# A change to a kernel

A Trainium2 kernel in Tile for eight cores. Each change is traced through the code before it is run; then its result is given, and at the end why.

## The inputs

From the reference program:

~~~python
D_MODEL = 1024
BATCH = 1
SEQ = 1024
DEPTH = 2
N_A = DEPTH // 2
N_B = DEPTH - N_A
HEAD_DIM = 64
MIX_WIDTH = D_MODEL
MEM_LEN = 256
MEM_HEADS = 4
MEM_WIDTH = MEM_HEADS * HEAD_DIM
MAIN_WIDTH = MIX_WIDTH - MEM_WIDTH
POOL_WINDOWS = (2, 4, 8, 16)
POOL_GROUPS = len(POOL_WINDOWS)
POOL_GROUP_DIM = MAIN_WIDTH // POOL_GROUPS
SWA_Q_HEADS = MAIN_WIDTH // HEAD_DIM
SWA_KV_HEADS = 4
SWA_GROUP = SWA_Q_HEADS // SWA_KV_HEADS
KV_WIDTH = 2 * SWA_KV_HEADS * HEAD_DIM
MEM_KV_WIDTH = 2 * MEM_WIDTH
WINDOW = 128
BLOCK = 128
D_FF = 4 * D_MODEL
EPS = 1e-6
kernel_name = "yoco_pool_swa_sink_hybrid"
_drawn_inputs = setup_float32
def setup_float32(seed: int = 0) -> dict:
    key = jax.random.key(0)
    ks = jax.random.split(key, 20)
    f32 = jnp.float32
    def nrm(k, shape, scale):
        return jax.random.normal(k, shape, f32) * scale
    def gain(k, shape):
        return 1.0 + 0.02 * jax.random.normal(k, shape, f32)
    return {
        "x": nrm(ks[0], (BATCH, SEQ, D_MODEL), 1.0),
        "mem": nrm(ks[1], (BATCH, MEM_LEN, D_MODEL), 1.0),
        "norm_mix": gain(ks[2], (DEPTH, D_MODEL)),
        "w_in": nrm(ks[3], (DEPTH, D_MODEL, MIX_WIDTH), D_MODEL ** -0.5),
        "pool_w": nrm(ks[4], (N_A, POOL_GROUPS, POOL_GROUP_DIM, POOL_GROUP_DIM), POOL_GROUP_DIM ** -0.5),
        "pool_scale": gain(ks[5], (N_A, MAIN_WIDTH)),
        "kv_norm": gain(ks[6], (D_MODEL,)),
        "w_kv": nrm(ks[7], (D_MODEL, KV_WIDTH), D_MODEL ** -0.5),
        "k_norm": gain(ks[8], (HEAD_DIM,)),
        "q_norm": gain(ks[9], (N_B, HEAD_DIM)),
        "sinks": nrm(ks[10], (N_B, SWA_Q_HEADS), 0.5),
        "mem_norm": gain(ks[11], (DEPTH, D_MODEL)),
        "w_mem_kv": nrm(ks[12], (DEPTH, D_MODEL, MEM_KV_WIDTH), D_MODEL ** -0.5),
        "mem_q_norm": gain(ks[13], (DEPTH, HEAD_DIM)),
        "mem_k_norm": gain(ks[14], (DEPTH, HEAD_DIM)),
        "w_out": nrm(ks[15], (DEPTH, MIX_WIDTH, D_MODEL), MIX_WIDTH ** -0.5),
        "norm_mlp": gain(ks[16], (DEPTH, D_MODEL)),
        "w_up": nrm(ks[17], (DEPTH, D_MODEL, D_FF), D_MODEL ** -0.5),
        "w_down": nrm(ks[18], (DEPTH, D_FF, D_MODEL), D_FF ** -0.5),
    }
def setup_float32(seed=0):
    import zlib
    import numpy as np
    out = dict(_drawn_inputs(seed))
    spreads = {}
    factors = {'norm_mix': 3.985,
     'pool_scale': 4.198,
     'kv_norm': 8.0,
     'k_norm': 8.0,
     'q_norm': 8.0,
     'sinks': 200.0,
     'mem_norm': 8.0,
     'mem_q_norm': 8.0,
     'mem_k_norm': 8.0,
     'norm_mlp': 2.696}
    for name, (base, spread) in spreads.items():
        noise = np.random.default_rng([zlib.crc32(name.encode()), seed]).standard_normal(out[name].shape)
        drawn = base * np.exp(spread * noise) if base else spread * noise
        out[name] = __import__('jax').numpy.asarray(drawn.astype(out[name].dtype))
    for name, factor in factors.items():
        out[name] = (out[name] * factor).astype(out[name].dtype)
    return out
def setup_inputs():
    return {k: jnp.asarray(v).astype(jnp.bfloat16) for k, v in setup_float32(0).items()}
~~~

## The kernel

This version passes the check below. Parts that the changes do not touch are left out, as marked.

~~~python
from contextlib import ExitStack
from concourse import bass, mybir
from concourse.libnrt import PhysicalAddress
from concourse.replica_groups import get_dma_mask_from_physical, logical_to_physical_core_id
F32 = mybir.dt.float32
F16 = mybir.dt.float16
BF = mybir.dt.bfloat16
ACT = mybir.ActivationFunctionType
OP = mybir.AluOpType
AX = mybir.AxisListType
EPS = 1e-6
NEG = -1.0e30
def input_shard_spec():
    return {
        "w_up": (None, None, "hbm"),
        "w_down": (None, "hbm", None),
        "pool_w": (None, "hbm", None, None),
        "pool_scale": (None, "hbm"),
        "sinks": (None, "hbm"),
    }
def kernel(tc, ins, outs):
    with ExitStack() as es:
        _body(tc, ins, outs, es)
def _body(tc, ins, outs, es):
    nc = tc.nc
    pe, dve, act, gp, sp = nc.tensor, nc.vector, nc.scalar, nc.gpsimd, nc.sync
    out = outs[0]
    cst = es.enter_context(tc.sbuf_pool(name="cst", bufs=1))
    wts = es.enter_context(tc.sbuf_pool(name="wts", bufs=1))
    per = es.enter_context(tc.sbuf_pool(name="per", bufs=1))
    wk = es.enter_context(tc.sbuf_pool(name="wk", bufs=2))
    ps = es.enter_context(tc.psum_pool(name="ps", bufs=2))
    def mm_ps(name):
        return ps.tile([128, 512], F32, name=name, tag="mm", bufs=4)
    def at_ps(name):
        return ps.tile([128, 512], F32, name=name, tag="at", bufs=2)
    def tr_ps(name):
        return ps.tile([128, 8, 128], F16, name=name, tag="tr", bufs=2)
# ... lines 39 to 250 stand in the diff
            for arm in tc.SwitchCoreId([mybir.EngineType.Pool], n=128):
                L = arm.logical
# ... lines 253 to 263 stand in the diff
            for arm in tc.SwitchCoreId([mybir.EngineType.Pool], n=128):
                L = arm.logical
                base, r = L - L % 8, L % 8
                tgt = logical_to_physical_core_id(base)
                pa = PhysicalAddress.from_phys(tgt)
                if r >= 2:
                    hf = r % 2
                    cc.remote_dma(gat[b][:, r // 2 - 1, 512 * hf:512 * hf + 512], src[:, 512 * hf:512 * hf + 512],
                                  remote_sem=cc.sems[i], pid=pa.pnc, routing_id=pa.rid,
                                  dma_engine_mask=get_dma_mask_from_physical(arm.pa.phys, tgt))
                if r == 0:
                    tot = sum(get_dma_mask_from_physical(logical_to_physical_core_id(base + q), tgt).bit_count()
                              for q in range(2, 8))
                    cc.wait_inc(cc.sems[i], tot, acquire=[gat[b][:]])
# ... lines 278 to 284 stand in the diff
            dve.tensor_scalar(out=xn[0:n, :], in0=src, scalar1=rs[0:n, :], scalar2=None, op0=OP.mult)
            return xn
        def transposed(xn, n, outs_):
            tp = tr_ps("tp")
            for c in range(8):
                pe.transpose(tp[:, c, 0:n], xn[0:n, 128 * c:128 * c + 128], ident[0:n, 0:n])
            for dst, g0 in outs_:
                dve.tensor_tensor(out=dst, in0=tp[:, :, 0:n], in1=gb(g0, n), op=OP.mult)
        def proj_T(dst_ps, wfn, xT, tsl):
            for c in range(8):
                pe.matmul(dst_ps, wfn(c), xT[:, c, tsl], start=(c == 0), stop=(c == 7))
        def key_norm(kps, n, col, dst):
            sq = wk.tile([128, 256], BF, name="ksq", tag="ksq")
            act.activation(out=sq[:, 0:n], in_=kps, func=ACT.Square)
            ms = at_ps("ms")
            pe.matmul(ms[:, 0:n], bdo[:], sq[:, 0:n], start=True, stop=True)
            rk = wk.tile([128, 256], F32, name="rk", tag="rk")
            rsqrt(rk[:, 0:n], ms[:, 0:n])
            for a in range(2):
                pr = slice(64 * a, 64 * a + 64)
                dve.scalar_tensor_tensor(out=dst[pr, a, :], in0=kps[pr], scalar=kg[pr, col:col + 1],
                                         in1=rk[pr, 0:n], op0=OP.mult, op1=OP.mult)
        def halves(ap):
            return ap.rearrange("p (x y) -> p x y", y=64)[:, ::3, :]
        memT = [per.tile([128, 8, 256], F16, name=f"memT{l}") for l in range(2)]
        def mem_prep():
            for c in range(2):
                xn = norm_rows(mem_sb[c][:], 128, "m")
                transposed(xn, 128, [(memT[l][:, :, 128 * c:128 * c + 128], G_MEM[l]) for l in range(2)])
        def mem_kv(l):
            kp = mm_ps("mk_ps")
            proj_T(kp[:, 0:256], lambda c: wmk[l][:, c, 0, :], memT[l], slice(0, 256))
            key_norm(kp[:, 0:256], 256, l, mkp[l])
            vp = mm_ps("mv_ps")
            for mc in range(2):
                for c in range(8):
                    pe.matmul(vp[:, 128 * mc:128 * mc + 128], memT[l][:, c, 128 * mc:128 * mc + 128],
                              wmk[l][:, c, 1, :], start=(c == 0), stop=(c == 7))
                act.copy(out=halves(mvp[l][:, mc, :]),
                         in_=vp[:, 128 * mc:128 * mc + 128].rearrange("p (a y) -> p a y", a=2))
        def q_stats(qps, dst_ps, col):
            qT = wk.tile([128, 128], F16, name="qT", tag="qT", bufs=10)
            act.copy(out=qT[:], in_=qps)
            sq = wk.tile([128, 128], BF, name="qsq", tag="qsq", bufs=4)
            act.activation(out=sq[:], in_=qps, func=ACT.Square)
            pe.matmul(dst_ps[:, col:col + 2], sq[:], hones[:], start=True, stop=True)
            return qT
        def q_rstd(st_ps, n):
            rq = wk.tile([128, 8], F32, name="rq", tag="rq", bufs=4)
            rsqrt(rq[:, 0:n], st_ps[:, 0:n])
# ... lines 335 to 349 left out
        def mem_attn(l, qT, rq, dst):
            s = at_ps("ms_ps")
            pe.matmul(s[:], qT[:], mkp[l][:].rearrange("p a m -> p (a m)"), start=True, stop=True)
            s3 = s[:].rearrange("p (a m) -> p a m", a=2)
            mx = wk.tile([128, 2], F32, name="mmx", tag="mmx")
            dve.tensor_reduce(out=mx[:], in_=s3, axis=AX.X, op=OP.max)
            nb = wk.tile([128, 2], F32, name="mnb", tag="mnb")
            dve.scalar_tensor_tensor(out=nb[:], in0=mx[:], scalar=-1.0, in1=rq, op0=OP.mult, op1=OP.mult)
            e = wk.tile([128, 2, 256], F16, name="me", tag="me")
            sm = wk.tile([128, 2], F32, name="msm", tag="msm")
            for a in range(2):
                act.activation(out=e[:, a, :], in_=s3[:, a, :], func=ACT.Exp, scale=rq[:, a:a + 1],
                               bias=nb[:, a:a + 1], accum_out=sm[:, a:a + 1])
            r = wk.tile([128, 2], F32, name="mr", tag="mr")
            dve.reciprocal(out=r[:], in_=sm[:])
            for a in range(2):
                dve.tensor_scalar(out=e[:, a, :], in0=e[:, a, :], scalar1=r[:, a:a + 1], scalar2=None, op0=OP.mult)
            pv(lambda a, c: e[:, a, 128 * c:128 * c + 128],
               lambda c, a: mvp[l][:, c, 128 * a:128 * a + 128], dst)
        def swa(b, qTs, rq, xT):
            sb = wk.tile([128, 6, 256], F32, name="sb", tag="sb", bufs=1)
            for i in range(3):
                s = at_ps("ss_ps")
                for k in range(2):
                    pe.matmul(s[:, 256 * k:256 * k + 256], qTs[i][:], kvp[b + k][:, 0:256], start=True, stop=True)
                s4 = s[:].rearrange("p (k a m) -> p a k m", k=2, a=2)
                for a in range(2):
                    h = 2 * i + a
                    dve.scalar_tensor_tensor(out=sb[:, h, :].rearrange("p (k m) -> p k m", k=2), in0=s4[:, a],
                                             scalar=rq[:, h:h + 1], in1=bias[:, h], op0=OP.mult, op1=OP.add)
            mx = wk.tile([128, 6], F32, name="smx", tag="smx")
            dve.tensor_reduce(out=mx[:], in_=sb[:], axis=AX.X, op=OP.max)
            dve.tensor_tensor(out=mx[:], in0=mx[:], in1=sinkf, op=OP.max)
            ng = wk.tile([128, 6], F32, name="sng", tag="sng")
            dve.tensor_scalar(out=ng[:], in0=mx[:], scalar1=-1.0, scalar2=None, op0=OP.mult)
            es_ = wk.tile([128, 6], F32, name="ses", tag="ses")
            dve.tensor_tensor(out=es_[:], in0=sinkf, in1=ng[:], op=OP.add)
            act.activation(out=es_[:], in_=es_[:], func=ACT.Exp)
            e = wk.tile([128, 6, 256], F16, name="se", tag="se", bufs=1)
            sm = wk.tile([128, 6], F32, name="ssm", tag="ssm")
            for h in range(6):
                act.activation(out=e[:, h, :], in_=sb[:, h, :], func=ACT.Exp, bias=ng[:, h:h + 1],
                               accum_out=sm[:, h:h + 1])
            dve.tensor_tensor(out=sm[:], in0=sm[:], in1=es_[:], op=OP.add)
            dve.reciprocal(out=sm[:], in_=sm[:])
            for h in range(6):
                dve.tensor_scalar(out=e[:, h, :], in0=e[:, h, :], scalar1=sm[:, h:h + 1], scalar2=None, op0=OP.mult)
            for i in range(3):
                pv(lambda a, c: e[:, 2 * i + a, 128 * c:128 * c + 128],
                   lambda c, a: kvp[b + c][:, 256 + 128 * a:384 + 128 * a], xT[:, i, :])
        h = [per.tile([128, 1024], F32, name=f"h{b}") for b in range(2)]
        def partial_out(b, nk, lfn, rfn, key, base):
# ... lines 402 to 416 stand in the diff
        xT_ = [per.tile([128, 8, 128], F16, name=f"xTa{b}") for b in range(2)]
        xK_ = [per.tile([128, 8, 128], F16, name=f"xTk{b}", tag=f"xk{b}") for b in range(2)]
        aT_ = [per.tile([128, 4, 128], F16, name=f"aT{b}") for b in range(2)]
        def mlp_up(l, b):
            xn = norm_rows(h[b][:], 128, "u")
            transposed(xn, 128, [(xT_[b][:], G_MLP[l])])
            for i in range(4):
# ... lines 424 to 430 stand in the diff
                dve.tensor_tensor(out=zT[b][:, 4 * i:4 * i + 4, :].rearrange("p m t -> p (m t)"),
# ... lines 432 to 438 stand in the diff
        st0 = {}
        for b in (1, 0):
            xn = norm_rows(xs[b][:], 128, "x")
            transposed(xn, 128, [(xT_[b][:], G_MIX[0])])
        xn = norm_rows(xh[:], 16, "h")
        transposed(xn, 16, [(xhT[:], G_MIX[0])])
        mem_prep()
        for b in (1, 0):
            up = mm_ps("u_ps")
            for c in range(8):
                pe.matmul(up[:, 0:384], xT_[b][:, c, :], wi[0][:, c, :], start=(c == 0), stop=(c == 7))
            act.copy(out=u[b][:], in_=up[:, 0:384])
            qp = mm_ps("q_ps")
            proj_T(qp[:, 0:128], lambda c: wq[0][:, c, :], xT_[b], slice(0, 128))
            qT = q_stats(qp[:, 0:128], qp[:, 256:264], 0)
            st0[b] = (qT, q_rstd(qp[:, 256:264], 2))
        up = mm_ps("uh_ps")
        for c in range(8):
            pe.matmul(up[0:16, 0:384], xhT[:, c, :], wi[0][:, c, :], start=(c == 0), stop=(c == 7))
        act.copy(out=uh[:], in_=up[0:16, 0:384])
        mem_kv(0)
        def pool_mix(b):
            d = mm_ps("d_ps")
            own = (pow0, pow1)[b]
            spec = ((0, 0, 0, 1), (128, 1, 0, 2), (384, 2, 1, 1))
            for col, ck, j0, nj in spec:
                dst = d[:, col:col + 128 * nj]
                pe.matmul(dst, u[b][:, 128 * ck:128 * ck + 128],
                          own[:, j0:j0 + nj, :].rearrange("p j t -> p (j t)"), start=True, stop=False)
                if b == 1:
                    pe.matmul(dst, u[0][:, 128 * ck:128 * ck + 128],
                              ppr1[:, j0:j0 + nj, :].rearrange("p j t -> p (j t)"), start=False, stop=True)
                else:
                    pe.matmul(dst, uh[:, 128 * ck:128 * ck + 128],
                              ppr0[:, j0:j0 + nj, :].rearrange("p j t -> p (j t)"), start=False, stop=True)
            dT = wk.tile([128, 4, 128], F16, name="dT", tag="dT")
            act.copy(out=dT[:].rearrange("p s t -> p (s t)"), in_=d[:])
            mx = mm_ps("mx_ps")
            for oc, ks in enumerate(((0, 1), (0, 1, 2, 3), (2, 3))):
                for i, k in enumerate(ks):
                    pe.matmul(mx[:, 128 * oc:128 * oc + 128], wb[:, k, 128 * oc:128 * oc + 128], dT[:, k, :],
                              start=(i == 0), stop=(i == len(ks) - 1))
            dve.tensor_tensor(out=aT_[b][:, 0:3, :], in0=mx[:, 0:384].rearrange("p (c t) -> p c t", c=3),
                              in1=gb(G_PS, 128, 3), op=OP.mult)
        for b in (1, 0):
            pool_mix(b)
            qT, rq = st0[b]
# ... lines 486 to 491 stand in the diff
        wkv = wts.tile([128, 8, 2, 128], BF, name="wkv", tag="wmk0")
        load_pair_cols(wkv, ins["w_kv"])
        load_wi(1)
        load_wo(1)
        load_up(1)
        for b in (1, 0):
            mlp_down(0, b, f"d_{b}")
        load_down(1)
        st1 = {}
        for b in (1, 0):
            finish_sum(b, f"d_{b}")
            xn = norm_rows(h[b][:], 128, "y")
            transposed(xn, 128, [(xK_[b][:], G_KV), (xT_[b][:], G_MIX[1])])
            kp = mm_ps("kv_ps")
            proj_T(kp[:, 0:128], lambda c: wkv[:, c, 0, :], xK_[b], slice(0, 128))
            for c in range(8):
                pe.matmul(kp[:, 128:256], xK_[b][:, c, :], wkv[:, c, 1, :], start=(c == 0), stop=(c == 7))
            dst = kvp[b + 1]
# ... lines 510 to 516 stand in the diff
            for i in range(4):
                if i < 3:
                    proj_T(qp[:, 128 * i:128 * i + 128],
                           lambda c: wi[1][:, c, 128 * i:128 * i + 128],
                           xT_[b], slice(0, 128))
                else:
                    proj_T(qp[:, 384:512], lambda c: wq[1][:, c, :], xT_[b], slice(0, 128))
                qTs.append(q_stats(qp[:, 128 * i:128 * i + 128], stp, 2 * i))
            st1[b] = (qTs, q_rstd(stp, 8))
        for b in (1, 0):
            qTs, rq = st1[b]
            mem_attn(1, qTs[3], rq[:, 6:8], aT_[b][:, 3, :])
            swa(b, qTs, rq, aT_[b])
            if b == 1:
                dve.tensor_scalar(out=bias[:, :, 0], in0=bias[:, :, 0], scalar1=fm[:], scalar2=None, op0=OP.add)
            out_proj(1, b, aT_[b], f"o_{b}", h[b][:])
        for b in (1, 0):
            finish_sum(b, f"o_{b}")
            mlp_up(1, b)
# ... lines 536 to 542 stand in the diff
                r0 = 256 * (g + 1) + 128 * b
                (sp, act)[g % 2].dma_start(out=out[0, r0:r0 + 128, :], in_=gat[b][:, g, :])
~~~

## The check

Each version is built for the chip and then run in the instruction-level simulator with its race detector on. The run must end, and the outputs must be finite and agree with the reference within bounds. A version can fail by a data race, a semaphore race, a deadlock, NaN or inf, wrong values, a read of memory that it has not written, or a refusal by the build. The simulator fills memory that was never written with NaN and refuses most reads of bytes that still belong to an earlier tile. Tile gives a tile its slot at its first write; tiles of one tag take their slots in the order in which the code first writes them, while other ready work may be reordered; a deadlock over slots is found when the kernel is built. The race detector takes semaphore waits and drains, with what follows from them, as order. Queue order serves between TensorE's matmuls and transposes, except in the row-tile case below; on another engine it does not order a compute instruction's write after an earlier compute instruction's read, whatever the distance. It also counts as data races, when nothing orders them, two engines on one PSUM bank and 32-partition quadrant, reads included; two matmuls from different row tiles of one tiling mode into one bank and quadrant; and two Pool instructions in which different Q7 cores both read or both write the same 16 partitions, the cores being counted from each operand's start partition. A wait on an engine's compute instruction covers its earlier compute instructions. Most reads of SBUF or PSUM bytes last written under another tensor's name are refused, padding included.

## Change 1, to the kernel above

~~~diff
--- before.py
+++ after.py
@@ -39,212 +39,224 @@
     pid = nc.partition_id()
     t_ = pid % 2
     g_ = pid // 2
-    recvs = {k: per.tile([128, 1024], F16, name=f"rc_{k}") for k in
-             ("o_1", "o_0", "d_1", "d_0")}
+    recvs = {(k, b, n): per.tile([128, 512], F16, name=f"rc_{k}{b}{n}") for k in "od" for b in (1, 0) for n in (0, 1)}
     kvp = [per.tile([128, 512], F16, name=f"kvp{i}") for i in range(3)]
     gat = [per.tile([128, 3, 1024], BF, name=f"gat{b}") for b in range(2)]
-    act.preload_act_table_set("natural_log_exp_and_others")
-    eps = cst.tile([128, 1], F32, name="eps")
-    gp.memset(eps[:], EPS)
-    def rsqrt(out_, ms):
-        p = out_.shape[0]
-        act.activation(out=out_, in_=ms, func=ACT.Ln, bias=eps[0:p, :])
-        act.activation(out=out_, in_=out_, func=ACT.Exp, scale=-0.5)
-    xs = [per.tile([128, 1024], BF, name=f"x{b}", tag=f"xk{b}") for b in range(2)]
-    xh = per.tile([16, 1024], BF, name="xh", tag="fin0")
-    mem_sb = [per.tile([128, 1024], BF, name=f"mem{c}", tag=f"z{c}") for c in range(2)]
-    x = ins["x"]
-    for b in (1, 0):
-        sp.dma_start(out=xs[b][:], in_=x[0, bass.ds(g_ * 256 + 128 * b, 128), :])
-    sp.dma_start(out=xh[:], in_=x[0, bass.ds((g_ * 256 + 1008) % 1024, 16), :])
-    GN = 67
-    grow = cst.tile([GN, 128], BF, name="grow")
-    gp.memset(grow[:], 0.0)
-    def row8(r, name, l=None):
-        src = ins[name][l] if l is not None else ins[name][:]
-        return src.rearrange("(c p) -> c p", p=128)
-    act.dma_start(out=grow[0:16, :], in_=ins["norm_mix"][:, :].rearrange("l (c p) -> (l c) p", p=128))
-    act.dma_start(out=grow[16:32, :], in_=ins["mem_norm"][:, :].rearrange("l (c p) -> (l c) p", p=128))
-    for i, c0 in enumerate((0, 64)):
-        act.dma_start(out=grow[57:59, c0:c0 + 64], in_=ins["mem_q_norm"][:, :])
-        act.dma_start(out=grow[59:61, c0:c0 + 64], in_=ins["mem_k_norm"][:, :])
-        act.dma_start(out=grow[61:62, c0:c0 + 64], in_=ins["q_norm"][:, :])
-        act.dma_start(out=grow[62:63, c0:c0 + 64], in_=ins["k_norm"][:].rearrange("(a c) -> a c", a=1))
-    act.dma_start(out=grow[63:66, :], in_=ins["pool_scale"][0].rearrange("(c p) -> c p", p=128))
-    act.dma_start(out=grow[32:48, :], in_=ins["norm_mlp"][:, :].rearrange("l (c p) -> (l c) p", p=128))
-    act.dma_start(out=grow[48:56, :], in_=ins["kv_norm"][:].rearrange("(c p) -> c p", p=128))
-    G_MIX, G_MEM, G_MLP, G_KV = (0, 8), (16, 24), (32, 40), 48
-    G_MQ, G_MK, G_Q, G_K, G_PS = 57, 59, 61, 62, 63
-    sink_raw = cst.tile([128, 6], BF, name="sink_raw")
-    act.dma_start(out=sink_raw[:], in_=ins["sinks"][0:1, :].to_broadcast([128, 6]))
-    wi = [wts.tile([128, 8, 384], BF, name="wi0", tag="wi"), None]
-    wq = [wts.tile([128, 8, 128], BF, name="wq0", tag="wq"), None]
-    wmk = [wts.tile([128, 8, 2, 128], BF, name="wmk0", tag="wmk0"), wts.tile([128, 8, 2, 128], BF, name="wmk1")]
-    wo = [wts.tile([128, 4, 1024], BF, name="wo0", tag="wo"), None]
-    wb = wts.tile([128, 4, 384], BF, name="wb")
-    gp.memset(wb[:], 0.0)
-    def load_wi(l):
-        v = ins["w_in"][l].rearrange("(c p) n -> p c n", p=128)
-        if l == 0:
-            sp.dma_start(out=wi[l][:], in_=v[:, :, bass.ds(t_ * 384, 384)])
-        else:
-            wi[1] = wts.tile([128, 8, 384], BF, name="wi1", tag="wi")
-            wq[1] = wts.tile([128, 8, 128], BF, name="wq1", tag="wq")
+    for q in gat:
+        dve.memset(q[:], 0.0)
+    NX = 21
+    slot = [0]
+    with tc.collective(replica_groups=[list(range(8))],
+                       shared_outs=[*[r[:] for r in recvs.values()], kvp[0][:], *[q[:] for q in gat]],
+                       sems=NX) as cc:
+        act.preload_act_table_set("natural_log_exp_and_others")
+        eps = cst.tile([128, 1], F32, name="eps")
+        gp.memset(eps[:], EPS)
+        def rsqrt(out_, ms):
+            p = out_.shape[0]
+            act.activation(out=out_, in_=ms, func=ACT.Ln, bias=eps[0:p, :])
+            act.activation(out=out_, in_=out_, func=ACT.Exp, scale=-0.5)
+        xs = [per.tile([128, 1024], BF, name=f"x{b}", tag=f"xk{b}") for b in range(2)]
+        xh = per.tile([16, 1024], BF, name="xh", tag="fin0")
+        mem_sb = [per.tile([128, 1024], BF, name=f"mem{c}", tag=f"z{c}") for c in range(2)]
+        x = ins["x"]
+        for b in (1, 0):
+            sp.dma_start(out=xs[b][:], in_=x[0, bass.ds(g_ * 256 + 128 * b, 128), :])
+        sp.dma_start(out=xh[:], in_=x[0, bass.ds((g_ * 256 + 1008) % 1024, 16), :])
+        grow = cst.tile([32, 128], BF, name="grow")
+        grow2 = cst.tile([70, 128], BF, name="grow2")
+        G_MIX, G_MEM = (0, 8), (16, 24)
+        G_MLP, G_KV, G_PS, G_MQ, G_MK, G_Q, G_K = (32, 40), 48, 56, 96, 98, 100, 101
+        act.dma_start(out=grow[0:16, :], in_=ins["norm_mix"][:, :].rearrange("l (c p) -> (l c) p", p=128))
+        act.dma_start(out=grow[16:32, :], in_=ins["mem_norm"][:, :].rearrange("l (c p) -> (l c) p", p=128))
+        gp.memset(grow2[0:64, :], 0.0)
+        gp.dma_start(out=grow2[64:66, 0:64], in_=ins["mem_q_norm"][:, :])
+        gp.dma_start(out=grow2[66:68, 0:64], in_=ins["mem_k_norm"][:, :])
+        gp.dma_start(out=grow2[68:69, 0:64], in_=ins["q_norm"][:, :])
+        gp.dma_start(out=grow2[69:70, 0:64], in_=ins["k_norm"][:].rearrange("(a c) -> a c", a=1))
+        gp.dma_start(out=grow2[24:27, :], in_=ins["pool_scale"][0].rearrange("(c p) -> c p", p=128))
+        gp.dma_start(out=grow2[0:16, :], in_=ins["norm_mlp"][:, :].rearrange("l (c p) -> (l c) p", p=128))
+        gp.dma_start(out=grow2[16:24, :], in_=ins["kv_norm"][:].rearrange("(c p) -> c p", p=128))
+        sink_raw = cst.tile([128, 6], BF, name="sink_raw")
+        gp.dma_start(out=sink_raw[:], in_=ins["sinks"][0:1, :].to_broadcast([128, 6]))
+        dve.tensor_copy(out=grow2[64:70, 64:128], in_=grow2[64:70, 0:64])
+        wi = [wts.tile([128, 8, 384], BF, name="wi0", tag="wi"), None]
+        wq = [wts.tile([128, 8, 128], BF, name="wq0", tag="wq"), None]
+        wmk = [wts.tile([128, 8, 2, 128], BF, name="wmk0", tag="wmk0"), wts.tile([128, 8, 2, 128], BF, name="wmk1")]
+        wo = [wts.tile([128, 4, 1024], BF, name="wo0", tag="wo"), None]
+        wb = wts.tile([128, 4, 384], BF, name="wb")
+        gp.memset(wb[:], 0.0)
+        inflight = []
+        ahead = [8]
+        def load(out_, in_):
+            depth = ahead[0]
+            d = sp.dma_start(out=out_, in_=in_)
+            inflight.append(d)
+            if len(inflight) > depth:
+                tc.add_manual_dep(d.ins, inflight[-1 - depth].ins.name,
+                                  mybir.DependencyInfo(mybir.DependencyClass.Sync, mybir.DependencyReason.DATA),
+                                  reason="bounded queue ahead of the exchanges")
+        def load_wi(l):
+            v = ins["w_in"][l].rearrange("(c p) n -> p c n", p=128)
+            if l == 0:
+                load(wi[l][:], v[:, :, bass.ds(t_ * 384, 384)])
+            else:
+                wi[1] = wts.tile([128, 8, 384], BF, name="wi1", tag="wi")
+                wq[1] = wts.tile([128, 8, 128], BF, name="wq1", tag="wq")
+                for i in range(3):
+                    for a in range(2):
+                        load(wi[1][:, :, 128 * i + 64 * a:128 * i + 64 * a + 64], v[:, :, bass.ds(t_ * 384 + 192 * a + 64 * i, 64)])
+            load(wq[l][:], v[:, :, bass.ds(t_ * 128 + 768, 128)])
+        def load_pair_cols(dst, src):
+            v = src.rearrange("(c p) n -> p c n", p=128)
+            for a in range(2):
+                load(dst[:, :, a, :], v[:, :, bass.ds(t_ * 128 + 256 * a, 128)])
+        def load_wo(l):
+            v = ins["w_out"][l]
+            if l == 1:
+                wo[1] = wts.tile([128, 4, 1024], BF, name="wo1", tag="wo")
+            if l == 0:
+                load(wo[l][:, 0:3, :], v[bass.ds(t_ * 384, 384), :].rearrange("(c p) n -> p c n", p=128))
+            else:
+                for a in range(2):
+                    load(wo[l][64 * a:64 * a + 64, 0:3, :], v[bass.ds(t_ * 384 + 192 * a, 192), :].rearrange("(c p) n -> p c n", p=64))
+            load(wo[l][:, 3, :], v[bass.ds(t_ * 128 + 768, 128), :])
+        wu = [[None] * 8, [None] * 8]
+        wd = [[None] * 8, [None] * 8]
+        def load_up(l):
+            v = ins["w_up"][l].rearrange("(c p) n -> p c n", p=128)
+            for i in range(8):
+                wu[l][i] = wts.tile([128, 8, 256], BF, name=f"wu{l}_{i}", tag=f"wu{i}")
+                load(wu[l][i][:], v[:, :, 256 * i:256 * i + 256])
+        def load_down(l):
+            v = ins["w_down"][l].rearrange("(i c p) n -> i p c n", p=128, c=2)
+            for i in range(8):
+                wd[l][i] = wts.tile([128, 2, 1024], BF, name=f"wd{l}_{i}", tag=f"wd{i}")
+                load(wd[l][i][:], v[i])
+        load_wi(0)
+        for c in range(2):
+            load(mem_sb[c][:], ins["mem"][0, 128 * c:128 * c + 128, :])
+        load_pair_cols(wmk[0], ins["w_mem_kv"][0])
+        pw = ins["pool_w"][0]
+        load(wb[:, 0, 0:192], pw[0, 0:128, :])
+        load(wb[0:64, 1, 0:192], pw[0, 128:192, :])
+        load(wb[64:128, 2, 192:384], pw[1, 0:64, :])
+        load(wb[:, 3, 192:384], pw[1, 64:192, :])
+        load_wo(0)
+        ahead[0] = 3
+        load_up(0)
+        load_down(0)
+        load_pair_cols(wmk[1], ins["w_mem_kv"][1])
+        ident = cst.tile([128, 128], F16, name="ident")
+        gp.memset(ident[:], 1.0)
+        gp.affine_select(out=ident[:], in_=ident[:], pattern=[[-1, 128]], compare_op=OP.is_equal, fill=0.0,
+                         base=0, channel_multiplier=1)
+        identb = cst.tile([128, 128], BF, name="identb")
+        dve.tensor_copy(out=identb[:], in_=ident[:])
+        bdo = cst.tile([128, 128], BF, name="bdo")
+        gp.memset(bdo[:], 0.0)
+        gp.memset(bdo[0:64, 0:64], 1.0 / 64)
+        gp.memset(bdo[64:128, 64:128], 1.0 / 64)
+        hones = cst.tile([128, 2], BF, name="hones")
+        gp.memset(hones[:], 0.0)
+        gp.memset(hones[0:64, 0:1], 1.0 / 64)
+        gp.memset(hones[64:128, 1:2], 1.0 / 64)
+        ids = cst.tile([128, 8], F32, name="ids")
+        gp.iota(ids[:], [[1, 8]], base=0, channel_multiplier=0, allow_small_or_imprecise_dtypes=True)
+        idf = cst.tile([128, 1], F32, name="idf")
+        dve.tensor_copy(out=idf[:], in_=ids[:, bass.ds(pid, 1)])
+        tf = cst.tile([128, 1], F32, name="tf")
+        par = cst.tile([128, 4, 2], F32, name="par")
+        gp.iota(par[:], [[0, 4], [1, 2]], base=0, channel_multiplier=0, allow_small_or_imprecise_dtypes=True)
+        dve.tensor_copy(out=tf[:], in_=par[:].rearrange("p a b -> p (a b)")[:, bass.ds(pid, 1)])
+        ng0 = cst.tile([128, 1], F32, name="ng0")
+        dve.tensor_scalar(out=ng0[:], in0=idf[:], scalar1=2.0, scalar2=None, op0=OP.is_ge)
+        fm = cst.tile([128, 1], F32, name="fm")
+        dve.tensor_scalar(out=fm[:], in0=ng0[:], scalar1=-NEG, scalar2=NEG, op0=OP.mult, op1=OP.add)
+        sfac = cst.tile([128, 1], F32, name="sfac")
+        dve.tensor_scalar(out=sfac[:], in0=tf[:], scalar1=15.0 / 16, scalar2=-1.0, op0=OP.mult, op1=OP.add)
+        wj = cst.tile([128, 2], F32, name="wj")
+        dve.tensor_scalar(out=wj[:, 0:1], in0=tf[:], scalar1=6.0, scalar2=2.0, op0=OP.mult, op1=OP.add)
+        dve.tensor_scalar(out=wj[:, 1:2], in0=tf[:], scalar1=12.0, scalar2=4.0, op0=OP.mult, op1=OP.add)
+        rwj = cst.tile([128, 2], F32, name="rwj")
+        dve.reciprocal(out=rwj[:], in_=wj[:])
+        tmp = wk.tile([128, 1536], F32, name="tmp", tag="sb", bufs=1)
+        tmps = [tmp[:, 128 * i:128 * i + 128] for i in range(12)]
+        dio = tmps[0]
+        gp.iota(dio, [[1, 128]], base=0, channel_multiplier=-1, allow_small_or_imprecise_dtypes=True)
+        tok1 = tmps[1]
+        gp.iota(tok1, [[1, 128]], base=1, channel_multiplier=0, allow_small_or_imprecise_dtypes=True)
+        pow1 = cst.tile([128, 2, 128], F16, name="pow1")
+        pow0 = cst.tile([128, 2, 128], F16, name="pow0")
+        ppr1 = cst.tile([128, 2, 128], F16, name="ppr1")
+        ppr0 = cst.tile([16, 2, 128], F16, name="ppr0")
+        ge0 = tmps[2]
+        dve.tensor_scalar(out=ge0, in0=dio, scalar1=0.0, scalar2=None, op0=OP.is_ge)
+        for j in range(2):
+            band = tmps[3 + j]
+            dve.scalar_tensor_tensor(out=band, in0=dio, scalar=wj[:, j:j + 1], in1=ge0,
+                                     op0=OP.is_lt, op1=OP.mult)
+            dve.scalar_tensor_tensor(out=pow1[:, j, :], in0=band, scalar=rwj[:, j:j + 1], in1=ident[:],
+                                     op0=OP.mult, op1=OP.subtract)
+            cnt = tmps[5 + j]
+            dve.tensor_scalar(out=cnt, in0=tok1, scalar1=wj[:, j:j + 1], scalar2=wj[:, j:j + 1],
+                              op0=OP.min, op1=OP.subtract)
+            big = cst.tile([128, 1], F32, name=f"big{j}")
+            dve.tensor_scalar(out=big[:], in0=ng0[:], scalar1=-1.0, scalar2=1.0, op0=OP.mult, op1=OP.add)
+            dve.tensor_scalar(out=cnt, in0=cnt, scalar1=big[:], scalar2=wj[:, j:j + 1], op0=OP.mult, op1=OP.add)
+            dve.reciprocal(out=cnt, in_=cnt)
+            dve.tensor_tensor(out=cnt, in0=cnt, in1=band, op=OP.mult)
+            dve.tensor_tensor(out=pow0[:, j, :], in0=cnt, in1=ident[:], op=OP.subtract)
+            wm = cst.tile([128, 2], F32, name=f"wm{j}")
+            dve.tensor_scalar(out=wm[:, 0:1], in0=wj[:, j:j + 1], scalar1=-128.0, scalar2=None, op0=OP.add)
+            dve.tensor_scalar(out=wm[:, 1:2], in0=wj[:, j:j + 1], scalar1=-16.0, scalar2=None, op0=OP.add)
+            rz = cst.tile([128, 1], F32, name=f"rz{j}")
+            dve.tensor_tensor(out=rz[:], in0=rwj[:, j:j + 1], in1=ng0[:], op=OP.mult)
+            dve.tensor_scalar(out=ppr1[:, j, :], in0=dio, scalar1=wm[:, 0:1], scalar2=rwj[:, j:j + 1],
+                              op0=OP.is_lt, op1=OP.mult)
+            dve.tensor_scalar(out=ppr0[:, j, :], in0=dio[0:16], scalar1=wm[0:16, 1:2], scalar2=rz[0:16, :],
+                              op0=OP.is_lt, op1=OP.mult)
+        bias = cst.tile([128, 6, 2, 128], F32, name="bias")
+        sink = cst.tile([128, 3, 2], F32, name="sink")
+        dve.tensor_copy(out=sink[:], in_=sink_raw[:].rearrange("p (a i) -> p i a", a=2))
+        sinkf = sink[:].rearrange("p i a -> p (i a)")
+        mkp = [per.tile([128, 2, 256], F16, name=f"mkp{l}") for l in range(2)]
+        mvp = [per.tile([128, 2, 256], F16, name=f"mvp{l}") for l in range(2)]
+        for z in (*mkp, *mvp, kvp[1], kvp[2]):
+            gp.memset(z[:], 0.0)
+        def build_bias():
+            btmp = wk.tile([128, 512], F32, name="btmp", tag="zr")
+            dist = btmp[:, 0:256].rearrange("p (k m) -> p k m", k=2)
+            gp.iota(dist, [[-128, 2], [-1, 128]], base=128, channel_multiplier=1, allow_small_or_imprecise_dtypes=True)
+            mask = btmp[:, 256:512].rearrange("p (k m) -> p k m", k=2)
+            m2 = bias[:, 0]
+            gp.tensor_scalar(out=mask, in0=dist, scalar1=0.0, scalar2=NEG, op0=OP.is_lt, op1=OP.mult)
+            gp.tensor_scalar(out=m2, in0=dist, scalar1=128.0, scalar2=NEG, op0=OP.is_ge, op1=OP.mult)
+            gp.tensor_tensor(out=mask, in0=mask, in1=m2, op=OP.add)
+            gp.tensor_scalar(out=dist, in0=dist, scalar1=sfac[:], scalar2=None, op0=OP.mult)
             for i in range(3):
                 for a in range(2):
-                    sp.dma_start(out=wi[1][:, :, 128 * i + 64 * a:128 * i + 64 * a + 64],
-                                 in_=v[:, :, bass.ds(t_ * 384 + 192 * a + 64 * i, 64)])
-        sp.dma_start(out=wq[l][:], in_=v[:, :, bass.ds(t_ * 128 + 768, 128)])
-    def load_pair_cols(dst, src):
-        v = src.rearrange("(c p) n -> p c n", p=128)
-        for a in range(2):
-            sp.dma_start(out=dst[:, :, a, :], in_=v[:, :, bass.ds(t_ * 128 + 256 * a, 128)])
-    def load_wo(l):
-        v = ins["w_out"][l]
-        if l == 1:
-            wo[1] = wts.tile([128, 4, 1024], BF, name="wo1", tag="wo")
-        if l == 0:
-            sp.dma_start(out=wo[l][:, 0:3, :],
-                         in_=v[bass.ds(t_ * 384, 384), :].rearrange("(c p) n -> p c n", p=128))
-        else:
-            for a in range(2):
-                sp.dma_start(out=wo[l][64 * a:64 * a + 64, 0:3, :],
-                             in_=v[bass.ds(t_ * 384 + 192 * a, 192), :].rearrange("(c p) n -> p c n", p=64))
-        sp.dma_start(out=wo[l][:, 3, :], in_=v[bass.ds(t_ * 128 + 768, 128), :])
-    wu = [[None] * 4, [None] * 4]
-    wd = [[None] * 4, [None] * 4]
-    def load_up(l):
-        v = ins["w_up"][l].rearrange("(c p) n -> p c n", p=128)
-        for i in range(4):
-            wu[l][i] = wts.tile([128, 8, 512], BF, name=f"wu{l}_{i}", tag=f"wu{i}")
-            sp.dma_start(out=wu[l][i][:], in_=v[:, :, 512 * i:512 * i + 512])
-    def load_down(l):
-        v = ins["w_down"][l].rearrange("(i c p) n -> i p c n", p=128, c=4)
-        for i in range(4):
-            wd[l][i] = wts.tile([128, 4, 1024], BF, name=f"wd{l}_{i}", tag=f"wd{i}")
-            sp.dma_start(out=wd[l][i][:], in_=v[i])
-    load_wi(0)
-    for c in range(2):
-        sp.dma_start(out=mem_sb[c][:], in_=ins["mem"][0, 128 * c:128 * c + 128, :])
-    load_pair_cols(wmk[0], ins["w_mem_kv"][0])
-    pw = ins["pool_w"][0]
-    sp.dma_start(out=wb[:, 0, 0:192], in_=pw[0, 0:128, :])
-    sp.dma_start(out=wb[0:64, 1, 0:192], in_=pw[0, 128:192, :])
-    sp.dma_start(out=wb[64:128, 2, 192:384], in_=pw[1, 0:64, :])
-    sp.dma_start(out=wb[:, 3, 192:384], in_=pw[1, 64:192, :])
-    load_wo(0)
-    load_up(0)
-    load_down(0)
-    load_pair_cols(wmk[1], ins["w_mem_kv"][1])
-    ident = cst.tile([128, 128], F16, name="ident")
-    gp.memset(ident[:], 1.0)
-    gp.affine_select(out=ident[:], in_=ident[:], pattern=[[-1, 128]], compare_op=OP.is_equal, fill=0.0,
-                     base=0, channel_multiplier=1)
-    identb = cst.tile([128, 128], BF, name="identb")
-    dve.tensor_copy(out=identb[:], in_=ident[:])
-    bdo = cst.tile([128, 128], BF, name="bdo")
-    gp.memset(bdo[:], 0.0)
-    gp.memset(bdo[0:64, 0:64], 1.0 / 64)
-    gp.memset(bdo[64:128, 64:128], 1.0 / 64)
-    hones = cst.tile([128, 2], BF, name="hones")
-    gp.memset(hones[:], 0.0)
-    gp.memset(hones[0:64, 0:1], 1.0 / 64)
-    gp.memset(hones[64:128, 1:2], 1.0 / 64)
-    ids = cst.tile([128, 8], F32, name="ids")
-    gp.iota(ids[:], [[1, 8]], base=0, channel_multiplier=0, allow_small_or_imprecise_dtypes=True)
-    idf = cst.tile([128, 1], F32, name="idf")
-    dve.tensor_copy(out=idf[:], in_=ids[:, bass.ds(pid, 1)])
-    tf = cst.tile([128, 1], F32, name="tf")
-    par = cst.tile([128, 4, 2], F32, name="par")
-    gp.iota(par[:], [[0, 4], [1, 2]], base=0, channel_multiplier=0, allow_small_or_imprecise_dtypes=True)
-    dve.tensor_copy(out=tf[:], in_=par[:].rearrange("p a b -> p (a b)")[:, bass.ds(pid, 1)])
-    ng0 = cst.tile([128, 1], F32, name="ng0")
-    dve.tensor_scalar(out=ng0[:], in0=idf[:], scalar1=2.0, scalar2=None, op0=OP.is_ge)
-    fm = cst.tile([128, 1], F32, name="fm")
-    dve.tensor_scalar(out=fm[:], in0=ng0[:], scalar1=-NEG, scalar2=NEG, op0=OP.mult, op1=OP.add)
-    sfac = cst.tile([128, 1], F32, name="sfac")
-    dve.tensor_scalar(out=sfac[:], in0=tf[:], scalar1=15.0 / 16, scalar2=-1.0, op0=OP.mult, op1=OP.add)
-    wj = cst.tile([128, 2], F32, name="wj")
-    dve.tensor_scalar(out=wj[:, 0:1], in0=tf[:], scalar1=6.0, scalar2=2.0, op0=OP.mult, op1=OP.add)
-    dve.tensor_scalar(out=wj[:, 1:2], in0=tf[:], scalar1=12.0, scalar2=4.0, op0=OP.mult, op1=OP.add)
-    rwj = cst.tile([128, 2], F32, name="rwj")
-    dve.reciprocal(out=rwj[:], in_=wj[:])
-    tmp = wk.tile([128, 1536], F32, name="tmp", tag="sb", bufs=1)
-    tmps = [tmp[:, 128 * i:128 * i + 128] for i in range(12)]
-    dio = tmps[0]
-    gp.iota(dio, [[1, 128]], base=0, channel_multiplier=-1, allow_small_or_imprecise_dtypes=True)
-    tok1 = tmps[1]
-    gp.iota(tok1, [[1, 128]], base=1, channel_multiplier=0, allow_small_or_imprecise_dtypes=True)
-    pow1 = cst.tile([128, 2, 128], F16, name="pow1")
-    pow0 = cst.tile([128, 2, 128], F16, name="pow0")
-    ppr1 = cst.tile([128, 2, 128], F16, name="ppr1")
-    ppr0 = cst.tile([16, 2, 128], F16, name="ppr0")
-    ge0 = tmps[2]
-    dve.tensor_scalar(out=ge0, in0=dio, scalar1=0.0, scalar2=None, op0=OP.is_ge)
-    for j in range(2):
-        band = tmps[3 + j]
-        dve.scalar_tensor_tensor(out=band, in0=dio, scalar=wj[:, j:j + 1], in1=ge0,
-                                 op0=OP.is_lt, op1=OP.mult)
-        dve.scalar_tensor_tensor(out=pow1[:, j, :], in0=band, scalar=rwj[:, j:j + 1], in1=ident[:],
-                                 op0=OP.mult, op1=OP.subtract)
-        cnt = tmps[5 + j]
-        dve.tensor_scalar(out=cnt, in0=tok1, scalar1=wj[:, j:j + 1], scalar2=wj[:, j:j + 1],
-                          op0=OP.min, op1=OP.subtract)
-        big = cst.tile([128, 1], F32, name=f"big{j}")
-        dve.tensor_scalar(out=big[:], in0=ng0[:], scalar1=-1.0, scalar2=1.0, op0=OP.mult, op1=OP.add)
-        dve.tensor_scalar(out=cnt, in0=cnt, scalar1=big[:], scalar2=wj[:, j:j + 1], op0=OP.mult, op1=OP.add)
-        dve.reciprocal(out=cnt, in_=cnt)
-        dve.tensor_tensor(out=cnt, in0=cnt, in1=band, op=OP.mult)
-        dve.tensor_tensor(out=pow0[:, j, :], in0=cnt, in1=ident[:], op=OP.subtract)
-        wm = cst.tile([128, 2], F32, name=f"wm{j}")
-        dve.tensor_scalar(out=wm[:, 0:1], in0=wj[:, j:j + 1], scalar1=-128.0, scalar2=None, op0=OP.add)
-        dve.tensor_scalar(out=wm[:, 1:2], in0=wj[:, j:j + 1], scalar1=-16.0, scalar2=None, op0=OP.add)
-        rz = cst.tile([128, 1], F32, name=f"rz{j}")
-        dve.tensor_tensor(out=rz[:], in0=rwj[:, j:j + 1], in1=ng0[:], op=OP.mult)
-        dve.tensor_scalar(out=ppr1[:, j, :], in0=dio, scalar1=wm[:, 0:1], scalar2=rwj[:, j:j + 1],
-                          op0=OP.is_lt, op1=OP.mult)
-        dve.tensor_scalar(out=ppr0[:, j, :], in0=dio[0:16], scalar1=wm[0:16, 1:2], scalar2=rz[0:16, :],
-                          op0=OP.is_lt, op1=OP.mult)
-    bias = cst.tile([128, 6, 2, 128], F32, name="bias")
-    dist = tmp[:, 896:1152].rearrange("p (k m) -> p k m", k=2)
-    gp.iota(dist, [[-128, 2], [-1, 128]], base=128, channel_multiplier=1, allow_small_or_imprecise_dtypes=True)
-    mask = tmp[:, 1152:1408].rearrange("p (k m) -> p k m", k=2)
-    m2 = bias[:, 0]
-    gp.tensor_scalar(out=mask, in0=dist, scalar1=0.0, scalar2=NEG, op0=OP.is_lt, op1=OP.mult)
-    gp.tensor_scalar(out=m2, in0=dist, scalar1=128.0, scalar2=NEG, op0=OP.is_ge, op1=OP.mult)
-    gp.tensor_tensor(out=mask, in0=mask, in1=m2, op=OP.add)
-    gp.tensor_scalar(out=dist, in0=dist, scalar1=sfac[:], scalar2=None, op0=OP.mult)
-    for i in range(3):
-        for a in range(2):
-            sl = 2.0 ** (-8.0 * (i + 3 * a + 1) / 12.0)
-            h = 2 * i + a
-            gp.tensor_scalar(out=bias[:, h], in0=dist, scalar1=sl, scalar2=None, op0=OP.mult)
-            gp.tensor_tensor(out=bias[:, h], in0=bias[:, h], in1=mask, op=OP.add)
-    sink = cst.tile([128, 3, 2], F32, name="sink")
-    dve.tensor_copy(out=sink[:], in_=sink_raw[:].rearrange("p (a i) -> p i a", a=2))
-    sinkf = sink[:].rearrange("p i a -> p (i a)")
-    mkp = [per.tile([128, 2, 256], F16, name=f"mkp{l}") for l in range(2)]
-    mvp = [per.tile([128, 2, 256], F16, name=f"mvp{l}") for l in range(2)]
-    for z in (*mkp, *mvp, kvp[1], kvp[2]):
-        gp.memset(z[:], 0.0)
-    for b in range(2):
-        gp.memset(gat[b][:], 0.0)
-    gt_ps = ps.tile([128, 128], BF, name="gt_ps", tag="tr", bufs=2)
-    pe.transpose(gt_ps[:, 0:GN], grow[:], identb[0:GN, 0:GN])
-    gc = cst.tile([128, GN], F32, name="gc")
-    dve.tensor_copy(out=gc[:], in_=gt_ps[:, 0:GN])
-    kg = cst.tile([128, 3], F32, name="kg")
-    dve.scalar_tensor_tensor(out=kg[:, 0:2], in0=gc[:, G_MQ:G_MQ + 2], scalar=0.125, in1=gc[:, G_MK:G_MK + 2],
-                             op0=OP.mult, op1=OP.mult)
-    dve.scalar_tensor_tensor(out=kg[:, 2:3], in0=gc[:, G_Q:G_Q + 1], scalar=0.125, in1=gc[:, G_K:G_K + 1],
-                             op0=OP.mult, op1=OP.mult)
-    def gb(base, n=128, cnt=8):
-        return gc[:, base:base + cnt].unsqueeze(2).to_broadcast([128, cnt, n])
-    NX = 12
-    slot = [0]
-    with tc.collective(replica_groups=[list(range(8))],
-                       shared_outs=[*[r[:] for r in recvs.values()], kvp[0][:], gat[0][:], gat[1][:]],
-                       sems=NX) as cc:
+                    sl = 2.0 ** (-8.0 * (i + 3 * a + 1) / 12.0)
+                    h = 2 * i + a
+                    gp.tensor_scalar(out=bias[:, h], in0=dist, scalar1=sl, scalar2=None, op0=OP.mult)
+                    gp.tensor_tensor(out=bias[:, h], in0=bias[:, h], in1=mask, op=OP.add)
+        gc1 = cst.tile([128, 32], F32, name="gc1")
+        gc2 = cst.tile([128, 70], F32, name="gc2")
+        gt_ps = ps.tile([128, 128], BF, name="gt_ps", tag="tr", bufs=2)
+        pe.transpose(gt_ps[:, 0:32], grow[:], identb[0:32, 0:32])
+        dve.tensor_copy(out=gc1[:], in_=gt_ps[:, 0:32])
+        gt2_ps = ps.tile([128, 128], BF, name="gt2_ps", tag="tr", bufs=2)
+        pe.transpose(gt2_ps[:, 0:70], grow2[:], identb[0:70, 0:70])
+        dve.tensor_copy(out=gc2[:], in_=gt2_ps[:, 0:70])
+        def gcol(base, cnt):
+            return gc1[:, base:base + cnt] if base < 32 else gc2[:, base - 32:base - 32 + cnt]
+        kg = cst.tile([128, 3], F32, name="kg")
+        dve.scalar_tensor_tensor(out=kg[:, 0:2], in0=gcol(G_MQ, 2), scalar=0.125, in1=gcol(G_MK, 2),
+                                 op0=OP.mult, op1=OP.mult)
+        dve.scalar_tensor_tensor(out=kg[:, 2:3], in0=gcol(G_Q, 1), scalar=0.125, in1=gcol(G_K, 1),
+                                 op0=OP.mult, op1=OP.mult)
+        def gb(base, n=128, cnt=8):
+            return gcol(base, cnt).unsqueeze(2).to_broadcast([128, cnt, n])
         def xchg(dst, src, step):
             i = slot[0]
             slot[0] += 1
@@ -253,11 +265,11 @@
                 tgt = logical_to_physical_core_id(L - L % 8 + step(L % 8))
                 pa = PhysicalAddress.from_phys(tgt)
                 m = get_dma_mask_from_physical(arm.pa.phys, tgt)
-                cc.remote_dma(dst[:], src[:], remote_sem=cc.sems[i], pid=pa.pnc, routing_id=pa.rid,
+                cc.remote_dma(dst, src, remote_sem=cc.sems[i], pid=pa.pnc, routing_id=pa.rid,
                               dma_engine_mask=m)
                 inv = next(r for r in range(8) if step(r) == L % 8)
                 frm = logical_to_physical_core_id(L - L % 8 + inv)
-                cc.wait_inc(cc.sems[i], get_dma_mask_from_physical(frm, arm.pa.phys).bit_count(), acquire=[dst[:]])
+                cc.wait_inc(cc.sems[i], get_dma_mask_from_physical(frm, arm.pa.phys).bit_count(), acquire=[dst])
         def gather(b, src):
             i = slot[0]
             slot[0] += 1
@@ -278,7 +290,11 @@
         def norm_rows(src, n, tag):
             junk = wk.tile([128, 1024], BF, name=f"jk{tag}", tag="junk", bufs=1)
             ss = wk.tile([128, 1], F32, name=f"ss{tag}", tag="ss", bufs=4)
-            act.activation(out=junk[0:n, :], in_=src, func=ACT.Square, scale=1.0 / 32, accum_out=ss[0:n, :])
+            ss2 = wk.tile([128, 2], F32, name=f"st{tag}", tag="ss2", bufs=4)
+            for i in range(2):
+                act.activation(out=junk[0:n, 512 * i:512 * i + 512], in_=src[:, 512 * i:512 * i + 512], func=ACT.Square,
+                               scale=1.0 / 32, accum_out=ss2[0:n, i:i + 1])
+            dve.tensor_tensor(out=ss[0:n, :], in0=ss2[0:n, 0:1], in1=ss2[0:n, 1:2], op=OP.add)
             rs = wk.tile([128, 1], F32, name=f"rs{tag}", tag="rs", bufs=4)
             rsqrt(rs[0:n, :], ss[0:n, :])
             xn = wk.tile([128, 1024], F16, name=f"xn{tag}", tag="xn")
@@ -402,15 +418,19 @@
             p = [mm_ps("po") for _ in range(2)]
             part = wk.tile([128, 1024], F16, name="part", tag="part")
             for n in range(2):
+                hs = slice(512 * n, 512 * n + 512)
                 for k in range(nk):
                     pe.matmul(p[n][:], lfn(k), rfn(k, n), start=(k == 0), stop=(k == nk - 1))
-            act.copy(out=part[:, 0:512], in_=p[0][:])
-            dve.tensor_copy(out=part[:, 512:1024], in_=p[1][:])
-            xchg(recvs[key], part, lambda r: r ^ 1)
-            dve.tensor_tensor(out=h[b][:], in0=base, in1=part[:], op=OP.add)
-            return part
+                if n == 0:
+                    act.copy(out=part[:, hs], in_=p[n][:])
+                else:
+                    dve.tensor_copy(out=part[:, hs], in_=p[n][:])
+                xchg(recvs[key[0], b, n][:], part[:, hs], lambda r: r ^ 1)
+                dve.tensor_tensor(out=h[b][:, hs], in0=base[:, hs], in1=part[:, hs], op=OP.add)
         def finish_sum(b, key):
-            dve.tensor_tensor(out=h[b][:], in0=h[b][:], in1=recvs[key][:], op=OP.add)
+            for n in range(2):
+                hs = slice(512 * n, 512 * n + 512)
+                dve.tensor_tensor(out=h[b][:, hs], in0=h[b][:, hs], in1=recvs[key[0], b, n][:], op=OP.add)
         def out_proj(l, b, xT, key, base):
             partial_out(b, 4, lambda k: xT[:, k, :], lambda k, n: wo[l][:, k, 512 * n:512 * n + 512], key, base)
         zT = [per.tile([128, 16, 128], BF, name=f"zT{b}", tag=f"z{b}") for b in range(2)]
@@ -424,7 +444,7 @@
                 z = mm_ps("z_ps")
                 for m in range(4):
                     for c in range(8):
-                        pe.matmul(z[:, 128 * m:128 * m + 128], wu[l][i][:, c, 128 * m:128 * m + 128],
+                        pe.matmul(z[:, 128 * m:128 * m + 128], wu[l][2 * i + m // 2][:, c, 128 * (m % 2):128 * (m % 2) + 128],
                                   xT_[b][:, c, :], start=(c == 0), stop=(c == 7))
                 zr = wk.tile([128, 512], F32, name="zr", tag="zr")
                 act.activation(out=zr[:], in_=z[:], func=ACT.Relu)
@@ -432,7 +452,7 @@
                                   in0=zr[:], in1=z[:], op=OP.mult)
         def mlp_down(l, b, key):
             partial_out(b, 16, lambda k: zT[b][:, k, :],
-                        lambda k, n: wd[l][k // 4][:, k % 4, 512 * n:512 * n + 512], key, h[b][:])
+                        lambda k, n: wd[l][k // 2][:, k % 2, 512 * n:512 * n + 512], key, h[b][:])
         xhT = per.tile([128, 8, 16], F16, name="xhT")
         u = [per.tile([128, 384], F16, name=f"u{b}") for b in range(2)]
         uh = per.tile([16, 384], F16, name="uh")
@@ -486,6 +506,7 @@
             mem_attn(0, qT, rq[:, 0:2], aT_[b][:, 3, :])
             out_proj(0, b, aT_[b], f"o_{b}", xs[b][:])
         mem_kv(1)
+        build_bias()
         for b in (1, 0):
             finish_sum(b, f"o_{b}")
             mlp_up(0, b)
@@ -510,7 +531,7 @@
             key_norm(kp[:, 0:128], 128, 2, dst[:, 0:256].rearrange("p (a t) -> p a t", a=2))
             act.copy(out=halves(dst[:, 256:512]), in_=kp[:, 128:256].rearrange("p (a y) -> p a y", a=2))
             if b == 1:
-                xchg(kvp[0], dst, lambda r: (r + 2) % 8)
+                xchg(kvp[0][:], dst[:], lambda r: (r + 2) % 8)
             qTs = []
             qp = mm_ps("q1_ps")
             stp = at_ps("st_ps")
@@ -536,7 +557,9 @@
         fin = [per.tile([128, 1024], BF, name=f"fin{b}", tag=f"fin{b}") for b in range(2)]
         for b in (1, 0):
             mlp_down(1, b, f"d_{b}")
-            dve.tensor_tensor(out=fin[b][:], in0=h[b][:], in1=recvs[f"d_{b}"][:], op=OP.add)
+            for n in range(2):
+                hs = slice(512 * n, 512 * n + 512)
+                dve.tensor_tensor(out=fin[b][:, hs], in0=h[b][:, hs], in1=recvs["d", b, n][:], op=OP.add)
             gather(b, fin[b])
             sp.dma_start(out=out[0, 128 * b:128 * b + 128, :], in_=fin[b][:])
             for g in range(3):
~~~

### Trace

1. The diff in order:
   - `recvs` becomes eight [128,512] tiles; the `gat` memsets move to VectorE ahead of the collective, which now opens before the setup; `NX` goes from 12 to 21.
   - `grow` splits into `grow` [32,128] and `grow2` [70,128], with `gc1`, `gc2` and `gcol`.
   - `load` adds manual dependencies; `wu` and `wd` become eight tiles each.
   - `dist` and `mask` leave `tmp` for `btmp` (tag `zr`) in `build_bias`, called after `mem_kv(1)`.
   - `xchg` takes access patterns; `norm_rows` squares in halves into `ss2`.
   - `partial_out`, `finish_sum` and `fin` work in halves; the MLP weight indices change.

2. Semaphores. `partial_out` runs for out_proj and mlp_down, two layers, two b: 8 calls, each with two `xchg`, so 16. The kvp ring adds 1 and `gather` adds 2, giving 19 slots, indices 0 to 18, under `NX = 21`. Before, the count was 8+1+2 = 11 under 12. Each index is used once, so no wait can be met by a second exchange's increments.

3. Can the two exchanges of one call block each other? Each arm issues `cc.remote_dma(dst, src, ...)` and then `cc.wait_inc`. For out_proj(0,1), a core sends half 0, waits for the partner's half 0, then sends half 1. The partner sends its half 0 before it waits. Half 1's matmuls and copy need nothing from Pool. The ring `(r + 2) % 8` also sends first. The final gather on r = 0 waits on cores 2 to 7, which need only their own pair partners' earlier d_1 sends for fin[1]. No cycle arises.

4. Reuse of a receive half: can layer 1's `recvs["o",1,0]` arrive before layer 0's was read?
   - The partner's layer-1 part for b=1 needs its `xT_[1]`, which needs `finish_sum(1, "d_1")`, which needs this core's d_1 halves.
   - Those come from `zT[1]`, made from `h[1]` after both halves of `finish_sum(1, "o_1")` had read `recvs["o",1,n]`.
   - For `recvs["d",1,n]`, the partner's second send needs its layer-1 `finish_sum(1, "o_1")`, hence this core's o_1 send, which follows this core's layer-0 d_1 read.
   - The b=0 chain is the same. The read is therefore ordered through the semaphores.

5. `part` halves. For n=0 ScalarE writes columns 0:512 and the remote DMA reads those; for n=1 VectorE writes 512:1024. The byte ranges are disjoint. The two PSUM tiles in `p` are separate `mm` tiles, so ScalarE's read of p[0] while TensorE writes p[1] is in another bank. `h[b][:, hs]` is written from `base[:, hs]`, and for `h` that is the same element-aligned half. The next call takes the other `part` slot, and reuse two calls later is a tracked access of the tile.

6. Gains. `gp.memset(grow2[0:64, :], 0.0)` covers rows 0 to 63. Rows 64 to 69 get columns 0:64 from four DMAs (64:66, 66:68, 68, 69). `grow2[64:70, 64:128]` comes from the VectorE copy, whose operands both start at partition 64. So all 70 rows are written before the transpose.
   - Column check: G_MLP 32 and 40 give gc2 0 and 8; G_KV 48 gives 16; G_PS 56 gives 24 to 26; G_MQ 96 gives 64; G_MK 98 gives 66; G_Q 100 gives 68; G_K 101 gives 69. Each agrees with its DMA row.
   - G_MEM[1] = 24 with 8 columns ends at 32, exactly `gc1`.
   - The transposes write 32 and 70 BF columns, both even; the Trainium skill's PSUM page says a 2-byte transpose writes pairs into one 4-byte word and an odd count spoils only the half-word after the last. Both inputs start at partition 0, and each output has its own `tr` tile.

7. Weight tiles. Per core w_up has 2048 columns: 8 tiles of 256. For i=0, m=0..3 gives tiles 0,0,1,1 with offsets 0,128,0,128; for i=3, m=3 gives tile 7 offset 128, column 1920 = 512·3+384. w_down rows are `(i c p)` with c=2, so k=0 is tile 0 part 0, k=7 tile 3 part 1, and k=15 tile 7 part 1. Bytes are 4096 each, 8 per set, 32768 as before.

8. `load` dependencies. After the append, `inflight[-1 - depth]` is the load `depth` earlier: the ninth load refers to the first. After `ahead[0] = 3`, a load refers to the third before it. All edges point back. Layer-1 loads take slots freed by readers printed earlier: wkv after `mem_kv(0)`, wo1 after out_proj(0), `load_up(1)` after mlp_up(0), `load_down(1)` after mlp_down(0). Does an edge make a reader wait for a later load? `wmk1` follows `load_down(0)`, whose tiles are first fills needing no release. The chain ends.

9. `build_bias`. `btmp` is [128,512] F32 with tag `zr`, 2048 bytes like `zr`, and is written before mlp_up(0)'s first `zr`. `dist` fills 0:256 and `mask` 256:512, each written before it is read; `m2` lives in `bias[:, 0]`, later overwritten by h=0 after the `mask` add. All Pool operands are SBUF and start at partition 0, so each core stays on its own 16 partitions. The first reader of `bias` is swa(1) in layer 1, and the `fm` add comes after that. `tmp` still serves tmps 0 to 6, all written before use.

10. `norm_rows`. The two ScalarE squares accumulate 512 columns each into separate columns of `ss2[0:n]`, and VectorE adds them. With scale 1/32 each, the sum is the same mean over 1024. For n=16 only rows 0:16 are read.

11. `gat` and the earlier entry. The VectorE memsets precede `tc.collective(...)`, which names `gat` in `shared_outs`, so the entry has them as earlier accesses. `gat` is only rewritten by the gather at the end, after many exchanges. Each `recvs` half and `kvp[0]` is fully written by its exchange, acquired, then read. The setup's semaphores remain Tile's.

12. Space. `recvs` stays 8192 bytes, weights are unchanged, `btmp` shares `zr`; growth is a few hundred bytes from `grow2`, `gc2` and `ss2`. `fin` halves cover 0:1024 before `gather` and the output DMAs read.

13. Forecast: no fault survives. The riskiest new access is the partner's write into a receive half reused in layer 1; it is ordered by the d exchange, which `finish_sum` on both o halves precedes. The remaining doubt lies with the builder's handling of Pool setup work and manual dependencies inside the collective. A pass is expected.

Verdict before the run: it passes the check (chance of passing: 82 in 100).

### Result

The version passed the check.

## Why change 1 passed

A near version read memory that it had not written, or went out of bounds:

~~~text
concourse.bass_interp.WorkerFailure: Worker process crashed during simulation: 2 (exit code 1)
Worker 2 raised RuntimeError: Attempt to read data for sbuf tensor gat1_128 (id: 18) accessed memory that's uninitialized
~~~

From that version to this one:

~~~diff
--- before.py
+++ after.py
@@ -43,4 +43,6 @@
     kvp = [per.tile([128, 512], F16, name=f"kvp{i}") for i in range(3)]
     gat = [per.tile([128, 3, 1024], BF, name=f"gat{b}") for b in range(2)]
+    for q in gat:
+        dve.memset(q[:], 0.0)
     NX = 21
     slot = [0]
~~~

The place that could most easily have broken is `gat` on cores other than 0. In `gather`, only cores with `r >= 2` send, every send targets logical core `base`, and only the `r == 0` arm has `cc.wait_inc(..., acquire=[gat[b][:]])`. Yet the closing loop, `dma_start(out=out[0, r0:r0 + 128, :], in_=gat[b][:, g, :])`, sits outside the Switch with no rank test, so all eight cores read both `gat` tiles. On cores 1 to 7 no peer ever writes them.

The rule, from the code and the message, is that those bytes need a local write first. Here that is `for q in gat:` with `dve.memset(q[:], 0.0)`. The near version lacks exactly those two lines, and worker 2 stopped on `gat1_128` as uninitialized. `gat[1]` is also the first one read, since the loop runs `(1, 0)`.

The old kernel had the same protection as `gp.memset(gat[b][:], 0.0)` before its collective; this diff removes that line and puts the VectorE form ahead of `tc.collective`, whose `shared_outs` names `gat`. On core 0 the six senders, cores 2 to 7, fill three slices in two halves each, and the wait covers them.

On a chip. No chip run of this version is shown, and a pass in the simulator leaves that open.

The trace in hindsight. The forecast was right, but the deciding risk was only touched. Step 11 noted the memsets and their place before the collective, then said "`gat` is only rewritten by the gather at the end"; that holds on core 0 alone. On cores 1 to 7 nothing rewrites it, and the output DMAs read the memset's zeros.

Step 3 is false in "waits for the partner's half 0, then sends half 1": `cc.wait_inc` as written itself holds no engine and gates later accesses of the `acquire` buffer, so for the two exchanges of one call the absence of a cycle holds more simply. Recounted and sound: 19 slots against 21, the gain columns, the weight indices, 8192 bytes of `recvs`. The pass settles step 13's doubt over Pool setup and manual dependencies within the simulator only.

To carry over. When a change moves or removes a fill of a buffer that remote sends complete on one core only, check whether every core reads it afterwards, and find the local write that covers the cores that receive nothing.
